# A change to a kernel

A Trainium2 kernel in raw Bass. Each change is traced through the code before it is run; then its result is given, and at the end why.

## The inputs

From the reference program:

~~~python
D_MODEL = 1024
BATCH = 1
SEQ = 512
DEPTH = 2
GRID_W = 64
N_HEADS = 16
N_KV_HEADS = 4
HEAD_DIM = D_MODEL // N_HEADS
GROUP = N_HEADS // N_KV_HEADS
Q_BLOCK = 128
ROPE_THETA = 10000.0
ATTN_QKV = N_HEADS * HEAD_DIM + 2 * N_KV_HEADS * HEAD_DIM
GLA_HEADS = 4
GLA_DK = D_MODEL // 2 // GLA_HEADS
GLA_DV = D_MODEL // GLA_HEADS
GLA_QK = GLA_HEADS * GLA_DK
GLA_V = GLA_HEADS * GLA_DV
GATE_RANK = 16
GATE_TAU = 16.0
GLA_CHUNK = 64
GLA_IN = 2 * GLA_QK + 2 * GLA_V + 2 * GATE_RANK
D_FF = 4 * D_MODEL
N_MIXERS = 2
N_ATTN = (DEPTH + 1) // 2
N_GLA = DEPTH // 2
EPS = 1e-6
DEPTH_2 = 1
CHUNK = 64
HEAD_DIM_2 = 64
A_HEADS = 4
A_LEFT_CHUNKS = 8
A_MAX_REL = 128
B_HEADS = 4
C_HEADS = 4
IDX_HEADS = 4
IDX_DIM = 64
TOPK_MAX = 256
N_BRANCH = 3
MIX_W = 256
D_FF_2 = 2816
CONV_W = 3
NEG = -1e30
N_IN = sum(COL_SIZES)
_drawn_inputs = setup_inputs
def setup_inputs(seed=0):
    out = dict(first_inputs(seed))
    for name, value in second_inputs(seed + 1).items():
        if name != "x":
            out[name + "_2"] = value
    return out
def setup_inputs(seed=0):
    import zlib
    import numpy as np
    out = dict(_drawn_inputs(seed))
    spreads = {}
    factors = {'attn_q_norm': 5.477,
     'attn_k_norm': 5.869,
     'b_ada_2': 2.711,
     'b_gate_2': 27.701,
     'rel_table_2': 4.588,
     'conv_b_2': 8.0,
     'gla_b_gate': 2.755}
    for name, (base, spread) in spreads.items():
        noise = np.random.default_rng([zlib.crc32(name.encode()), seed]).standard_normal(out[name].shape)
        drawn = base * np.exp(spread * noise) if base else spread * noise
        out[name] = __import__('jax').numpy.asarray(drawn.astype(out[name].dtype))
    for name, factor in factors.items():
        out[name] = (out[name] * factor).astype(out[name].dtype)
    return out
~~~

## The kernel

This version passes the check below. Parts that the changes do not touch are left out, as marked.

~~~python
from contextlib import ExitStack
import numpy as np
import concourse.bass as bass
import concourse.mybir as mybir
F32 = mybir.dt.float32
F32R = mybir.dt.float32r
ALU = mybir.AluOpType
ACT = mybir.ActivationFunctionType
AX = mybir.AxisListType.X
P = 128
S = 512
D = 1024
KT = D // P
TT = S // P
# ... lines 15 to 19 left out
MLP_UNITS = D_FF // 256
# ... lines 21 to 29 left out
N_QKV, N_PROJ, N_MLP, N_GLA, N_MIX, N_GATE = 6, 4, 2 * MLP_UNITS, 13, 10, 16
N_FFN = 3 * FFN_UNITS
B_QKV = 0
B_WO0 = B_QKV + N_QKV
B_MLP0 = B_WO0 + N_PROJ
# ... lines 35 to 44 left out
PRM = {}
# ... lines 46 to 52 left out
IDENT, HALVES, ROT_A, ROT_B, CAUSAL, ADMIT = (P * i for i in range(6))
RESET = 6 * P
N_CON = RESET + S
def build(nc, xT_d, wb_d, ada_d, prm_d, con_d, rope_d, gup_d, rel_d, sel_d, out_d):
    with ExitStack() as ctx:
        def sb(name, shape, dt=F32, scope=ctx):
            return scope.enter_context(nc.sbuf_tensor(name, shape, dt))
        def sem(name):
            return ctx.enter_context(nc.semaphore(name))
        x = sb("x", [P, KT, S])
        h_hi = sb("h_hi", [P, KT, S], F32R)
        h_lo = sb("h_lo", [P, KT, S], F32R)
# ... lines 65 to 70 left out
        modT = sb("modT", [P, 48])
        gain2 = sb("gain2", [P, 4, KT])
        sq = sb("sq", [P, 2, 1024])
        rstd = sb("rstd", [P, S])
        cact = sb("cact", [P, KT])
        identr = sb("identr", [P, P], F32R)
        ps = ctx.enter_context(nc.psum_tensor("ps", [P, 8, S], F32))
        trow = sq[:].rearrange("p a (b s) -> p (a b) s", s=S)
        def pc(name, i=0, n=1):
            return prm[:, PRM[name] + i:PRM[name] + i + n]
        def mat(at):
            return con[:, at:at + P]
        def scoped(specs):
            with ExitStack() as scope:
                return {n: sb(n, s, d, scope) for n, s, d in specs}
# ... lines 86 to 101 stand in the diff
        with ExitStack() as scope:
            gl = {n: sb(n, s, F32, scope) for n, s in [
                ("g_q", [P, 2, GLA_H, S]), ("g_k", [P, 2, GLA_H, S]), ("g_v", [P, TT, D]), ("g_r", [P, KT, S]),
                ("g_a", [P, 2, TT, P]), ("g_dec", [P, 2, GLA_H, NCH]), ("g_tot", [P, GLA_H, NCH])]}
            with ExitStack() as s2:
                gl.update({n: sb(n, s, F32, s2) for n, s in [
                    ("g_x", [P, GLA_H, S]), ("g_t", [P, GLA_H, S]), ("g_z", [32, S]), ("g_up", [32, 2, S])]})
            with ExitStack() as s2:
                gl.update({n: sb(n, s, F32, s2) for n, s in [
                    ("g_s", [P, 2, NCH, GLA_DV]), ("g_kd", [P, 2, S]), ("g_kt", [P, 2, TT, P])]})
        with ExitStack() as scope:
            mx = {n: sb(n, s, d, scope) for n, s, d in [("x_yhi", [P, 6, S], F32R), ("x_ylo", [P, 6, S], F32R)]}
            with ExitStack() as s2:
                mx.update({n: sb(n, s, d, s2) for n, s, d in [
# ... lines 116 to 143 left out
        x_in = [sem(f"x_in{c}") for c in range(4)]
        prm_in, con_in, rope_in, rope2_in, gup_in = map(sem, ("prm_in", "con_in", "rope_in", "rope2_in", "gup_in"))
        ones_set, ident_set = sem("ones_set"), sem("ident_set")
        w_in = [sem("w_in0"), sem("w_in1")]
        hi_done, split_done = sem("hi_done"), sem("split_done")
        block_done = sem("block_done")
        n_sq, n_ssq, n_std = sem("n_sq"), sem("n_ssq"), sem("n_std")
        n_row, n_hi, n_app = sem("n_row"), sem("n_hi"), sem("n_app")
        chain = sem("dve_chain")
        achain = sem("act_chain")
        out_st = sem("out_st")
# ... lines 155 to 163 left out
        def split_hi(act, b, slot):
            act.wait_ge(w_in[slot], _land(b, slot))
            if not (isinstance(b, int) and b < 2):
                act.wait_ge(block_done, b - 1)
            act.activation(w_hi[:, slot], w_raw[:, slot], ACT.Copy).then_inc(hi_done, 1)
        def _land(b, slot):
            return 16 * (b // 2 + 1) if isinstance(b, int) else (b - slot) * 8 + 16
        def split_lo(dve, b, slot):
            dve.wait_ge(hi_done, b + 1)
            dve.tensor_tensor(w_lo[:, slot], w_raw[:, slot], w_hi[:, slot].bitcast(F32), ALU.subtract).then_inc(split_done, 1)
        def quarter_hi(act, b, slot, i):
            if i == 0:
                act.wait_ge(w_in[slot], _land(b, slot))
                act.wait_ge(block_done, b - 1)
            w = slice(512 * i, 512 * i + 512)
            ins = act.activation(w_hi[:, slot, w], w_raw[:, slot, w], ACT.Copy)
            if i == 3:
                ins.then_inc(hi_done, 1)
        def quarter_lo(dve, b, slot, i):
            if i == 0:
                dve.wait_ge(hi_done, b + 1)
            w = slice(512 * i, 512 * i + 512)
            ins = dve.tensor_tensor(w_lo[:, slot, w], w_raw[:, slot, w], w_hi[:, slot, w].bitcast(F32), ALU.subtract)
            if i == 3:
                ins.then_inc(split_done, 1)
        def next_hi(act, b, slot):
            if not (isinstance(b, int) and b >= N_BLOCKS):
                split_hi(act, b, slot)
        def next_lo(dve, b, slot):
            if not (isinstance(b, int) and b >= N_BLOCKS):
                split_lo(dve, b, slot)
        def three(pe, out, w, h, start, stop):
            pe.matmul(out, w[0], h[0], start=start, stop=False)
            pe.matmul(out, w[0], h[1], start=False, stop=False)
            return pe.matmul(out, w[1], h[0], start=False, stop=stop)
        def wtile(slot, at):
            return w_hi[:, slot, at:at + P], w_lo[:, slot, at:at + P]
        def pe_block(pe, b, slot, hh, pair, rows=None, ntiles=2, each=None, tiles=range(KT)):
            pe.wait_ge(split_done, b + 1)
            for k in tiles:
                if rows is not None:
                    pe.wait_ge(n_app, rows + k + 1)
                if each is not None:
                    each(k)
                for n in range(ntiles):
                    last = three(pe, ps[:, 2 * pair + n, :], wtile(slot, k * 256 + n * P),
                                 (hh[0][:, k, :], hh[1][:, k, :]), k == 0, k == KT - 1)
            return last.then_inc(block_done, 1) if KT - 1 in tiles else last
        def pe_token_block(pe, b, slot, pair, width=256, count=True, after=None):
            pe.wait_ge(split_done, b + 1)
            for t in range(TT):
                out = ps[:, 2 * pair + t // 2, (t % 2) * 256:(t % 2) * 256 + width]
                for k in range(KT):
                    rows = slice(t * P, (t + 1) * P)
                    w = slice(k * 256, k * 256 + width)
                    pe.matmul(out, h_hi[:, k, rows], w_hi[:, slot, w], start=k == 0, stop=False)
                    pe.matmul(out, h_lo[:, k, rows], w_hi[:, slot, w], start=False, stop=False)
                    last = pe.matmul(out, h_hi[:, k, rows], w_lo[:, slot, w], start=False, stop=k == KT - 1)
                if after is not None and t < TT - 1:
                    after(t)
            return last.then_inc(block_done, 1) if count else last
        def pair_(i):
            return ps[:, 2 * i:2 * i + 2, :]
        HH = (h_hi, h_lo)
# ... lines 228 to 257 left out
        def dve_norm_h(dve, n, m, gain, shift=None):
            dve_rstd(dve, n)
            for k in range(KT + 1):
                if k < KT:
                    if k >= 4:
                        dve.wait_ge(n_app, 8 * n + k - 3)
                    dve.scalar_tensor_tensor(out=trow[:, k % 4], in0=x[:, k, :], scalar=gain[:, k:k + 1], in1=rstd[:],
                                             op0=ALU.mult, op1=ALU.mult).then_inc(n_row, 1)
                if k >= 1:
# ... lines 267 to 269 left out
                    hi = h_hi[:, i, :].bitcast(F32)
                    if shift is None:
                        dve.tensor_tensor(h_lo[:, i, :], trow[:, i % 4], hi, ALU.subtract).then_inc(n_app, 1)
                    else:
                        dve.scalar_tensor_tensor(out=h_lo[:, i, :], in0=trow[:, i % 4], scalar=shift[:, i:i + 1], in1=hi,
                                                 op0=ALU.add, op1=ALU.subtract).then_inc(n_app, 1)
        def dve_norm_x(dve, n, gain):
            dve_rstd(dve, n)
            for k in range(KT):
                dve.scalar_tensor_tensor(out=x[:, k, :], in0=x[:, k, :], scalar=gain[:, k:k + 1], in1=rstd[:],
                                         op0=ALU.mult, op1=ALU.mult).then_inc(n_app, 1)
        def dve_norm_add(dve, n, gain):
            dve_rstd(dve, n)
            for k in range(KT + 1):
                if k < KT:
                    if k >= 4:
                        dve.wait_ge(n_app, 8 * n + k - 3)
                    dve.scalar_tensor_tensor(out=trow[:, k % 4], in0=y[:, k, :], scalar=gain[:, k:k + 1], in1=rstd[:],
                                             op0=ALU.mult, op1=ALU.mult).then_inc(y_row, 1)
                if k >= 1:
                    i = k - 1
                    dve.wait_ge(y_row, 8 * ynorms[n] + i + 1)
                    dve.tensor_tensor(x[:, i, :], x[:, i, :], trow[:, i % 4], ALU.add).then_inc(n_app, 1)
        y_row = sem("y_row")
        ynorms = {6: 0, 8: 1}
        proj_ev = sem("proj_ev")
        def proj_pair(i, j):
            return 3 if i < 2 and j == 0 else j % 2
        def pe_proj(pe, i, b0, hh, n, bank, each, tiles=range(KT)):
# ... lines 299 to 315 left out
        def dve_proj(dve, i, b0, dst, add):
            for j in range(4):
                b = b0 + j
                dve.wait_ge(block_done, b + 1)
                d = dst[:, 2 * j:2 * j + 2, :]
                if add:
                    dve.tensor_tensor(d, d, pair_(proj_pair(i, j)), ALU.add).then_inc(proj_ev, 1)
                else:
                    dve.tensor_copy(d, pair_(proj_pair(i, j))).then_inc(proj_ev, 1)
                if j < 3:
                    next_lo(dve, b + 2, b % 2)
        class Attention:
            def __init__(self, name, heads, causal, wide, nmax, total, rinv, ph, pl, th, tl):
                self.heads, self.causal, self.wide = heads, causal, wide
                self.nmax, self.total, self.rinv, self.ph, self.pl, self.th, self.tl = nmax, total, rinv, ph, pl, th, tl
                self.n = TT * heads
                self.S, self.top, self.exp, self.ri, self.hi, self.lo, self.T, self.th_c, self.tl_c, self.PV, self.oh, self.ol = (
                    sem(name + k) for k in ("_scores", "_max", "_exp", "_rinv", "_p_hi", "_p_lo", "_turned", "_t_hi", "_t_lo", "_pv", "_o_hi", "_o_lo"))
            def part(self, ap, u):
                n = self.tiles(u) * P
                return ap[:, u % 2 * 3 * P:u % 2 * 3 * P + n] if self.causal else ap[:, u % 2, 0:n]
            def tiles(self, u):
                return u % TT + 1 if self.causal else TT
# ... lines 339 to 341 left out
        def turned_places(A, th, u):
            qt, n = u % TT, A.tiles(u)
            if A.wide:
                return [(th[:, (u // TT) % 2, :, qt * P:(qt + 1) * P], 0, n)]
            if qt < 2:
                return [(th[:, (0, P)[qt]:(P, 3 * P)[qt]].rearrange("p (c q) -> p c q", q=P), 0, n)]
            body = th[:, 3 * P:9 * P].rearrange("p (c q) -> p c q", q=2 * P)[:, :, (qt - 2) * P:(qt - 1) * P]
            return [(body, 0, 3)] + ([(th[:, 9 * P:10 * P].rearrange("p (c q) -> p c q", q=P), 3, 1)] if qt == 3 else [])
        def wait_turned(engine, A, u):
            head, qt = divmod(u, TT)
            if A.wide and qt == 0 and head >= 2:
                engine.wait_ge(A.PV, TT * (head - 1))
            if A.causal and head >= 1:
                engine.wait_ge(A.PV, 2 * head + qt // 2 - 1)
        def pe_attend(pe, A, u0, u1, operands, values_of, first, second=None, third=None, fill=None):
            def scores(u):
                head, qt = divmod(u, TT)
# ... lines 359 to 365 stand in the diff
                three(pe, ps[:, 6 + u % 2, 0:nk], (qh[r, q], ql[r, q]), (kh[r, 0:nk], kl[r, 0:nk]), True, True).then_inc(A.S, 1)
            def turn(u):
                pe.wait_ge(A.lo, u + 1)
                if u >= 2:
                    pe.wait_ge(A.th_c, u - 1)
                    pe.wait_ge(A.tl_c, u - 1)
                for src, bank in ((A.ph, 2), (A.pl, 4)):
                    for c in range(A.tiles(u)):
                        w = slice(c * P, (c + 1) * P)
                        last = pe.transpose(ps[:, bank + u % 2, w].bitcast(F32R), A.part(src, u)[:, w], identr[:])
                last.then_inc(A.T, 1)
            def values(u):
                head, c = divmod(u, TT)
                if u == u0 + (0 if A.wide else 1) and third is not None:
                    third()
                if c < 2 and head >= 2:
                    pe.wait_ge(A.ol, head - 1)
                if A.wide:
                    if c == 0:
                        pe.wait_ge(A.th_c, TT * head + TT)
                        pe.wait_ge(A.tl_c, TT * head + TT)
                    last = three(pe, ps[:, head % 2, :], values_of(head, c), (A.th[:, head % 2, c, :], A.tl[:, head % 2, c, :]),
                                 c == 0, c == TT - 1)
                else:
                    pe.wait_ge(A.th_c, u + 1)
                    pe.wait_ge(A.tl_c, u + 1)
                    for k in range(c + 1):
                        at, n = pair_block(c // 2, k)
                        last = three(pe, ps[:, head % 2, (c + 1) * P - n:(c + 1) * P], values_of(head, k),
                                     (A.th[:, at:at + n], A.tl[:, at:at + n]), k == 0, k == c)
                last.then_inc(A.PV, 1)
# ... lines 397 to 408 left out
        def act_attend(act, A, u0, u1, source, dst, beside=None):
            def probs(u):
                act.wait_ge(A.top, u + 1)
                if u >= 3 and not A.causal:
                    act.wait_ge(A.lo, u - 2)
                n = A.tiles(u) * P
                act.activation(p_s[:, u % 3, 0:n], source(u), ACT.Exp, bias=A.nmax[:, u:u + 1],
                               accum_out=A.total[:, u:u + 1]).then_inc(A.exp, 1)
            def hi(u):
# ... lines 418 to 421 left out
                act.activation(A.part(A.ph, u), p_s[:, u % 3, 0:n], ACT.Copy, scale=A.rinv[:, u:u + 1]).then_inc(A.hi, 1)
            def turned(u):
                act.wait_ge(A.T, u + 1)
                wait_turned(act, A, u)
                src = ps[:, 2 + u % 2, :].rearrange("p (c q) -> p c q", q=P)
                for dst_, c, n in turned_places(A, A.th, u):
                    ins = act.activation(dst_, src[:, c:c + n, :], ACT.Copy)
                ins.then_inc(A.th_c, 1)
                if A.causal:
                    src = ps[:, 4 + u % 2, :].rearrange("p (c q) -> p c q", q=P)
                    for dst_, c, n in turned_places(A, A.tl, u):
                        ins = act.activation(dst_, src[:, c:c + n, :], ACT.Copy)
                    ins.then_inc(A.tl_c, 1)
            def out(head):
                r = slice(64 * (head % 2), 64 * (head % 2) + 64)
                act.wait_ge(A.PV, (TT if A.wide else 2) * (head + 1))
                act.activation(dst(head)[0][r], ps[r, head % 2, :], ACT.Copy).then_inc(A.oh, 1)
# ... lines 439 to 450 left out
        def dve_attend(dve, A, u0, u1, top, dst, beside=None):
            def rinv(u):
                dve.wait_ge(A.exp, u + 1)
                dve.reciprocal(A.rinv[:, u:u + 1], A.total[:, u:u + 1]).then_inc(A.ri, 1)
            def lo(u):
                dve.wait_ge(A.hi, u + 1)
# ... lines 457 to 460 left out
                dve.scalar_tensor_tensor(out=A.part(A.pl, u), in0=p_s[:, u % 3, 0:n], scalar=A.rinv[:, u:u + 1],
                                         in1=A.part(A.ph, u).bitcast(F32), op0=ALU.mult, op1=ALU.subtract).then_inc(A.lo, 1)
            def turned(u):
                if A.causal:
                    return
                dve.wait_ge(A.T, u + 1)
                wait_turned(dve, A, u)
                src = ps[:, 4 + u % 2, :].rearrange("p (c q) -> p c q", q=P)
                for dst_, c, n in turned_places(A, A.tl, u):
                    ins = dve.tensor_copy(dst_, src[:, c:c + n, :])
                ins.then_inc(A.tl_c, 1)
            def out(head):
                r = slice(64 * (head % 2), 64 * (head % 2) + 64)
                dve.wait_ge(A.oh, head + 1)
                hi, low = dst(head)
                dve.tensor_tensor(low[r], ps[r, head % 2, :], hi[r].bitcast(F32), ALU.subtract).then_inc(A.ol, 1)
            lag = 10 if A.wide else 7
            for s in range(u0, u1 + lag):
                if u0 <= s - 2 < u1:
                    lo(s - 2)
                if u0 <= s - 1 < u1:
                    rinv(s - 1)
                if s < u1:
                    top(s)
                if u0 <= s - 4 < u1:
                    turned(s - 4)
                if u0 <= s - lag < u1 and (s - lag) % TT == TT - 1:
# ... lines 488 to 498 stand in the diff
                if a == 0:
                    pe.wait_ge(con_in, 16)
                pe.wait_ge(a_raw, a + 1)
                if a >= 1:
                    pe.wait_ge(a_rows, a)
                for i in range(2):
                    pe.matmul(ps[:, 4 + i, :], mat(HALVES), at_["a_sq"][:, a % 2, i * S:(i + 1) * S], start=True, stop=True)
                for i in range(2):
                    last = pe.matmul(ps[:, 6 + i, :], mat(ROT_A), at_["a_g"][:, a % 2, i * S:(i + 1) * S], start=True, stop=True)
                last.then_inc(a_aux, 1)
            for j in range(N_QKV):
                b = B_QKV + j
# ... lines 511 to 533 stand in the diff
                act.wait_ge(a_aux, a + 1)
                if a >= 1:
                    act.wait_ge(a_rows, a)
                alink(act, act.activation(two(at_["a_rs"][:]), ps[:, 4:6, :], ACT.Ln, bias=pc("eps"), scale=1.0 / HD))
                act.activation(at_["a_rs"][:], at_["a_rs"][:], ACT.Exp, scale=-0.5).then_inc(a_rs, 1)
# ... lines 539 to 566 stand in the diff
                dve.wait_ge(a_aux, a + 1)
# ... lines 568 to 574 stand in the diff
                    ins = dve.tensor_tensor(at_["a_rot"][:, i * S:(i + 1) * S], ps[:, 6 + i, :], at_["a_sin"][:], ALU.mult)
                link(dve, ins)
                link(dve, dve.tensor_tensor(at_["a_rot"][:], at_["a_rot"][:], at_["a_g"][:, a % 2], ALU.add))
                dve.wait_ge(a_rs, a + 1)
# ... lines 579 to 604 stand in the diff
            if not (isinstance(u, int) and u < 2):
                pe.wait_ge(m_relu, c - 1)
            pe_block(pe, b, slot, HH, par, rows=rows)
        def mlp_out(pe, i, u, par, b, slot, after=None):
            c = MLP_UNITS * i + u
            pe.wait_ge(m_lo, c + 1)
            pe.wait_ge(split_done, b + 1)
            for q in range(4):
                if not (isinstance(u, int) and u == 0 and q < 2):
                    pe.wait_ge(m_add, 4 * c + q - 1)
                for k in range(2):
                    for n in range(2):
                        last = three(pe, ps[:, 4 + 2 * (q % 2) + n, :], wtile(slot, k * 1024 + (2 * q + n) * P),
                                     (ml["m_hi"][:, par, k, :], ml["m_lo"][:, par, k, :]), k == 0, k == 1)
                last.then_inc(m_out if q < 3 else block_done, 1)
                if after is not None:
                    after(q)
        def mlp_pe(pe, i, b0, n, after_norm=None):
            mlp_in(pe, i, 0, 0, b0, b0 % 2, rows=8 * (n - 1))
            def turn(it):
                for d in (1, 2):
                    mlp_in(pe, i, it * 2 + d, d % 2, it * 4 + (b0 + 2 * d - 1), (b0 + 1) % 2)
                    mlp_out(pe, i, it * 2 + (d - 1), (d - 1) % 2, it * 4 + (b0 + 2 * d), b0 % 2)
# ... lines 628 to 633 left out
            def after(q):
# ... lines 635 to 639 left out
        def mlp_act_in(act, i, u, par, b, slot, more=True):
            c = MLP_UNITS * i + u
            act.wait_ge(block_done, b + 1)
            if not (isinstance(u, int) and i == 0 and u < 2):
                act.wait_ge(m_lo, c - 1)
            act.activation(ml["m_r"][:, par].rearrange("p (a s) -> p a s", a=2), pair_(par), ACT.Relu).then_inc(m_relu, 1)
            split_hi(act, b + 2, slot)
            act.wait_ge(m_sq, c + 1)
            act.activation(ml["m_hi"][:, par], ml["m_r"][:, par].rearrange("p (a s) -> p a s", a=2), ACT.Copy).then_inc(m_hi, 1)
            if more:
                split_hi(act, b + 3, 1 - slot)
        def mlp_act(act, i, b0, n):
            mlp_act_in(act, i, 0, 0, b0, b0 % 2, more=False)
            def turn(it):
                for d in (1, 2):
                    mlp_act_in(act, i, it * 2 + d, d % 2, it * 4 + (b0 + 2 * d - 1), (b0 + 1) % 2)
# ... lines 656 to 664 left out
        def mlp_dve_add(dve, i, u, q, b):
# ... lines 666 to 668 left out
            else:
                dve.wait_ge(block_done, b + 1)
# ... lines 671 to 673 left out
            dve.tensor_tensor(xd, xd, pair_(2 + q % 2), ALU.add).then_inc(m_add, 1)
        def mlp_dve_in(dve, i, u, par, b, slot, prev=True):
# ... lines 676 to 678 left out
            dve.tensor_tensor(r, r, r, ALU.mult).then_inc(m_sq, 1)
# ... lines 680 to 685 left out
            dve.tensor_tensor(ml["m_lo"][:, par], r.rearrange("p (a s) -> p a s", a=2), ml["m_hi"][:, par].bitcast(F32),
                              ALU.subtract).then_inc(m_lo, 1)
# ... lines 688 to 691 left out
        def mlp_dve(dve, i, b0):
            mlp_dve_in(dve, i, 0, 0, b0, b0 % 2, prev=False)
            def turn(it):
                for d in (1, 2):
                    mlp_dve_in(dve, i, it * 2 + d, d % 2, it * 4 + (b0 + 2 * d - 1), (b0 + 1) % 2)
# ... lines 697 to 704 left out
        g_ev, g_ev2, g_log, g_xr, g_x2, g_b, g_e1, g_e2, g_qk = map(sem, (
# ... lines 706 to 798 left out
        def gla_act(act, b0):
# ... lines 800 to 817 left out
            def turned(h):
                for d in range(2):
                    act.wait_ge(g_kT, 2 * h + d + 1)
                    if h >= 1:
                        act.wait_ge(g_ckv, 4 * h)
                    act.activation(gl["g_kt"][:, d], ps[:, half_of(h) + 2 * d + 1, :].rearrange("p (t k) -> p t k", t=TT), ACT.Copy).then_inc(g_kc, 1)
# ... lines 824 to 866 left out
        def gla_dve(dve, b0):
# ... lines 868 to 941 left out
            def root(h):
                dve.wait_ge(g_rt, h + 1)
                for i in range(2):
                    if h == 0 and i == 0:
                        dve.wait_ge(n_app, 24)
                    ins = dve.scalar_tensor_tensor(out=sq[:, 1, i * S:(i + 1) * S], in0=ps[:, half_of(h) + i, :], scalar=pc("out_g", i),
                                                   in1=rstd[:], op0=ALU.mult, op1=ALU.mult)
                ins.then_inc(g_or, 1)
# ... lines 950 to 979 left out
        ada_in, ada_row, ada_used, ada_sum, mod_set = [sem("ada_in0"), sem("ada_in1")], sem("ada_row"), sem("ada_used"), sem("ada_sum"), sem("mod_set")
        c_set, ada_acc_s = sem("c_set"), sem("ada_acc_s")
# ... lines 982 to 1020 left out
        X = Attention("x", 12, True, False, mx["x_nmax"], mx["x_sum"], mx["x_rinv"], mx["x_ph"], mx["x_pl"], mx["x_th"], mx["x_tl"])
# ... lines 1022 to 1157 left out
        def mix_dve(dve, b0):
            def tokens(i, n0, n1):
                return pair_(i).rearrange("p a (b n) -> p (a b) n", n=256)[:, :, n0:n1]
            def rope(a):
# ... lines 1162 to 1171 left out
                dst = mx["x_qi"][:] if a == 1 else two(mx["x_rot"][:])
                dve.tensor_tensor(dst, two(mx["x_rot"][:]), two(mx["x_g"][:]), ALU.add).then_inc(x_rot, 1)
                dve.wait_ge(x_rot, a + 1)
                if a != 1:
# ... lines 1176 to 1178 left out
                    hi, lo, n = (mx["c_kh"], mx["c_kl"], 1) if a == 0 else (mx["c_qh"], mx["c_ql"], 2)
# ... lines 1180 to 1194 left out
            def top_k(r0, r1):
                for r in range(r0, r1):
                    at = [0, 0]
# ... lines 1198 to 1209 left out
            def top(u):
                head, qt = divmod(u, TT)
# ... lines 1212 to 1314 left out
        def merge_act(act, b0):
            for p in range(4):
                for br in range(3):
# ... lines 1318 to 1321 left out
                    for n in range(2):
                        ins = act.activation(mx["x_gate"][:, br, n * S:(n + 1) * S], ps[:, 2 * gate_pair(p, br) + n, :], ACT.Sigmoid,
                                             bias=pc("b_gate", 8 * br + 2 * p + n))
# ... lines 1325 to 1358 left out
        def ffn_up(pe, u, b, slot, rows=None):
# ... lines 1360 to 1363 left out
        def ffn_down(pe, u, b, slot, after=None):
# ... lines 1365 to 1380 left out
        def ffn_pe(pe, b0, n):
# ... lines 1382 to 1391 left out
            ffn_down(pe, FFN_UNITS - 1, b0 + 3 * FFN_UNITS - 1, (b0 + 3 * FFN_UNITS - 1) % 2,
                     after=lambda q: pe_ssq(pe, n, q - 2, 2) if q >= 2 else None)
            pe_ssq(pe, n, 2, 2)
            pe_ssq(pe, n, 3, 2)
        def ffn_act(act, b0, n):
            def unit(u, b, d, first=False, last=False):
# ... lines 1398 to 1403 left out
                for i in range(2):
                    ins = act.activation(ff["f_c"][:, p_, i * S:(i + 1) * S], ps[:, i, :], ACT.Identity,
                                         bias=ff["f_prm"][:, p_, 4 * i + 3:4 * i + 4], scale=ff["f_prm"][:, p_, 4 * i + 2:4 * i + 3])
# ... lines 1407 to 1425 left out
        def ffn_dve(dve, b0):
            def params(u, d):
                at = PRM["conv"]
                src = prm[:, at + 8 * u:at + 8 * u + 8] if isinstance(u, int) else prm[:, bass.ds(u * 8 + at, 8)]
                dve.tensor_scalar(ff["f_prm"][:, d % 2, :], src, 1.0, None, ALU.mult).then_inc(f_pr, 1)
            def add(u, q, b):
# ... lines 1432 to 1438 left out
                dve.tensor_tensor(yd, yd, pair_(2 + q % 2), ALU.add).then_inc(f_add, 1)
            def unit(u, b, d, first=False, last=False):
# ... lines 1441 to 1454 left out
                dve.wait_ge(block_done, b + 2)
# ... lines 1456 to 1458 left out
                dve.tensor_tensor(two(ff["f_r"][:, p_]), two(ff["f_c"][:, p_]), pair_(1), ALU.mult).then_inc(f_gm, 1)
# ... lines 1460 to 1466 left out
                dve.tensor_tensor(ff["f_lo"][:, p_], two(ff["f_r"][:, p_]), ff["f_hi"][:, p_].bitcast(F32), ALU.subtract).then_inc(f_ls, 1)
# ... lines 1468 to 1495 left out
def program(nc, block, e):
# ... lines 1497 to 1500 left out
    def _(sp):
# ... lines 1502 to 1508 left out
        sp.dma_start(e["at_"]["a_cos"][:], e["rope_d"][0]).then_inc(e["rope_in"], 16)
        sp.dma_start(e["at_"]["a_sin"][:], e["rope_d"][1]).then_inc(e["rope_in"], 16)
# ... lines 1511 to 1529 left out
        sp.dma_start(e["mx"]["x_bias"][:], e["rel_d"]).then_inc(e["bias_in"], 16)
        sp.dma_start(e["con"][0:4, RESET:RESET + 4 * P], e["sel_d"]).then_inc(e["sel_in"], 16)
        loads(B_MIX + 2, B_FFN + 2)
        loads(B_FFN + 2, N_BLOCKS)
        od = out_d.rearrange("(k p) s -> p k s", p=P)
        for j in range(4):
            sp.wait_ge(e["n_app"], 8 * 8 + 2 * j + 2)
            sp.dma_start(od[:, 2 * j:2 * j + 2, :], x[:, 2 * j:2 * j + 2, :]).then_inc(e["out_st"], 16)
        sp.wait_ge(e["out_st"], 64)
# ... lines 1539 to 1545 stand in the diff
        e["ada_pool"](pool, 1)
    @block.scalar
    def _(act):
        act.wait_ge(e["prm_in"], 16)
        act.activation(e["cact"][:], e["pc"]("c", 0, 8), ACT.Silu).then_inc(e["c_set"], 1)
        act.preload_act_table_set("natural_log_exp_and_others")
        for j in range(4):
            act.wait_ge(e["x_in"][j], 16)
# ... lines 1554 to 1558 left out
        e["act_proj"](act, 0, B_WO0, 1, x, 6)
# ... lines 1560 to 1581 left out
    def _(dve):
# ... lines 1583 to 1588 left out
        dve.tensor_copy(e["identr"][:], e["mat"](IDENT)).then_inc(e["ident_set"], 1)
# ... lines 1590 to 1606 left out
        e["dve_proj"](dve, 2, B_WOUT, e["y"], False)
        e["dve_norm_add"](dve, 6, e["gain2"][:, 1])
        e["split_lo"](dve, B_FFN + 1, (B_FFN + 1) % 2)
        e["dve_norm_h"](dve, 7, 5, e["gain2"][:, 2], shift(1))
        e["ffn_dve"](dve, B_FFN)
        e["dve_norm_add"](dve, 8, e["gain2"][:, 3])
    @block.tensor
    def _(pe):
# ... lines 1615 to 1621 stand in the diff
        e["pe_proj"](pe, 1, B_WO1, e["HH"], 3, 6, lambda k: pe.wait_ge(e["g_ol"], k + 1))
        e["mlp_pe"](pe, 1, B_MLP1, 4)
        e["ada_pe"](pe, 1)
        e["pe_sums"](pe, 5, 2)
        e["mix_pe"](pe, B_MIX)
        e["merge_pe"](pe, B_GATE)
        pe.wait_ge(e["t_use"], 12)
        e["pe_proj"](pe, 2, B_WOUT, (e["mx"]["x_mhi"], e["mx"]["x_mlo"]), 6, 6, lambda k: pe.wait_ge(e["t_lo"], k // 2 + 1))
        e["pe_sums"](pe, 7, 2)
        e["ffn_pe"](pe, B_FFN, 8)
def pack_block(w):
    return w.reshape(KT, P, 256).transpose(1, 0, 2).reshape(P, 2048)
# ... lines 1634 to 1639 left out
def weight_blocks(i):
    out = []
    cols = lambda w, order=None: [pack_block(w[:, 256 * j:256 * j + 256]) for j in range(w.shape[1] // 256)]
# ... lines 1643 to 1695 left out
    for at, half in ((ROT_A, 16), (ROT_B, 32)):
# ... lines 1697 to 1705 left out
def rope_tables():
# ... lines 1707 to 1709 left out
    inv = theta ** (-np.arange(0, 32, 2, dtype=f) / f(32))
# ... lines 1711 to 1740 left out
~~~

## The check

Each version is built for the chip and then run in the instruction-level simulator with its race detector on. The run must end, and the outputs must be finite and agree with the reference within bounds. A version can fail by a data race, a semaphore race, a deadlock, NaN or inf, wrong values, a read of memory that it has not written, or a refusal by the build. The simulator fills memory that was never written with NaN and refuses most reads of bytes that still belong to an earlier tile.

## Change 1, to the kernel above

~~~diff
--- before.py
+++ after.py
@@ -86,16 +86,14 @@
         p_s = trow[:, 0:3]
         with ExitStack() as scope:
             at_ = {n: sb(n, s, d, scope) for n, s, d in [
-                ("a_kh", [P, 2, S], F32R), ("a_kl", [P, 2, S], F32R), ("a_qh", [P, 8, S], F32R), ("a_ql", [P, 8, S], F32R),
-                ("a_vh", [P, TT, 256], F32R), ("a_vl", [P, TT, 256], F32R),
-                ("a_ph", [P, 2, S], F32R), ("a_pl", [P, 2, S], F32R),
-                ("a_nmax", [P, 64], F32), ("a_sum", [P, 64], F32), ("a_rinv", [P, 64], F32)]}
+                ("a_q2", [P, 16, S], F32R), ("a_kh", [P, 4, S], F32R), ("a_kl", [P, 4, S], F32R),
+                ("a_vh", [P, TT, 4, P], F32R), ("a_vl", [P, TT, 4, P], F32R), ("a_nmax", [P, 64], F32)]}
             with ExitStack() as s2:
                 at_.update({n: sb(n, s, F32, s2) for n, s in [
                     ("a_sq", [P, 2, 1024]), ("a_g", [P, 2, 1024]), ("a_rs", [P, 1024]), ("a_rot", [P, 1024]),
                     ("a_cos", [P, S]), ("a_sin", [P, S])]})
             with ExitStack() as s2:
-                at_.update({n: sb(n, s, F32R, s2) for n, s in [("a_th", [P, 2, TT, S]), ("a_tl", [P, 2, TT, S])]})
+                at_.update({n: sb(n, s, F32, s2) for n, s in [("a_o", [P, 2, S]), ("a_inv", [P, S])]})
         ml = scoped([
             ("m_hi", [P, 2, 2, S], F32R), ("m_lo", [P, 2, 2, S], F32R), ("m_r", [P, 2, 1024], F32),
             ("ada_w", [P, 2, 2048], F32), ("ada_t", [P, 2, 256], F32), ("ada_acc", [P, HALF_ADA, 256], F32)])
@@ -359,7 +357,7 @@
                 if u == u0:
                     first()
                 if u >= 2:
-                    pe.wait_ge(A.exp if not A.causal else A.top, u - 1)
+                    pe.wait_ge(A.top, u - 1)
                 r = slice(64 * (head % 2), 64 * (head % 2) + 64)
                 qh, ql, kh, kl = operands(head)
                 q, nk = slice(qt * P, (qt + 1) * P), A.tiles(u) * P
@@ -488,11 +486,25 @@
                     out((s - lag) // TT)
                 if beside is not None:
                     beside(s)
-        A1 = Attention("a", 16, False, True, at_["a_nmax"], at_["a_sum"], at_["a_rinv"], at_["a_ph"], at_["a_pl"], at_["a_th"], at_["a_tl"])
-        a_v_hi, a_v_lo, a_raw, a_aux, a_rs, a_rows, a_qhi, a_ready = map(sem, (
-            "a_v_hi", "a_v_lo", "a_raw", "a_aux", "a_rs_s", "a_rows", "a_qhi", "a_ready"))
+        a_raw, a_aux, a_rs, a_rows, a_qhi, a_ready, a_vset, a_v_hi, a_v_lo, a_dup = map(sem, (
+            "a_raw", "a_aux", "a_rs_s", "a_rows", "a_qhi", "a_ready", "a_vset", "a_v_hi", "a_v_lo", "a_dup"))
+        a_S, a_top, a_exp, a_T, a_th, a_tl, a_PV, a_ln, a_inv_s, a_on, a_oh, a_ol = map(sem, (
+            "a_scores", "a_max", "a_exp", "a_turned", "a_t_hi", "a_t_lo", "a_pv", "a_ln", "a_inv_s", "a_o_norm", "a_o_hi", "a_o_lo"))
         V_BLOCK = N_QKV - 1
         two = lambda ap: ap.rearrange("p (a s) -> p a s", a=2)
+        NU = 4 * 16
+        a_q2 = at_["a_q2"][:].rearrange("p (t r) s -> p t r s", r=2)
+        a_out = (a_q2[:, :, 0, :], a_q2[:, :, 1, :])
+        own = (slice(0, 64), slice(64, P))
+        A_LAG = 8
+        def a_pair(j):
+            return pair_((j + 1) % 2)
+        def kv_heads(name, r):
+            return at_[name][:].rearrange("p (g r) s -> p g r s", r=2)[:, :, r, :]
+        def v_heads(name, r):
+            return at_[name][:].rearrange("p t (g r) n -> p t g r n", r=2)[:, :, :, r, 64 * r:64 * r + 64]
+        def v_tokens(r):
+            return ps[:, 0:2, :].rearrange("p a (b g r d) -> p (a b) g r d", b=2, g=2, r=2)[:, :, :, r, :]
         def attn_pe(pe):
             def aux(j):
                 a = j
@@ -511,23 +523,59 @@
                 if j >= 2:
                     pe.wait_ge(a_raw, j - 1)
                 if j == V_BLOCK:
-                    pe_token_block(pe, b, b % 2, j % 2)
+                    pe_token_block(pe, b, b % 2, (j + 1) % 2, after=lambda t: aux(j - 1) if t == 1 else None)
                 else:
-                    pe_block(pe, b, b % 2, HH, j % 2, rows=0 if j == 0 else None)
-                if j >= 1:
-                    aux(j - 1)
-            pe.wait_ge(ident_set, 1)
-            pe.wait_ge(a_v_lo, 1)
-            pe.wait_ge(a_rows, V_BLOCK)
-            def operands(h):
-                if h == 4:
+                    pe_block(pe, b, b % 2, HH, (j + 1) % 2, rows=0 if j == 0 else None)
+                    if j >= 1:
+                        aux(j - 1)
+            def scores(u):
+                h, qt = divmod(u, TT)
+                if u == 0:
+                    pe.wait_ge(a_rs, V_BLOCK)
+                    pe.wait_ge(a_rows, V_BLOCK)
+                    pe.wait_ge(a_dup, 64)
+                    pe.wait_ge(a_ready, 2)
+                if u == 4 * TT:
                     pe.wait_ge(a_ready, V_BLOCK)
-                return at_["a_qh"][:, h // 2], at_["a_ql"][:, h // 2], at_["a_kh"][:, h // 8], at_["a_kl"][:, h // 8]
-            def project():
-                pe_block(pe, B_WO0, B_WO0 % 2, HH, proj_pair(0, 0), each=lambda k: pe.wait_ge(A1.ol, 2 * k + 2), tiles=range(KT - 1))
-            pe_attend(pe, A1, 0, A1.n, operands,
-                      lambda h, c: (at_["a_vh"][:, c, P * (h // 8):P * (h // 8) + P], at_["a_vl"][:, c, P * (h // 8):P * (h // 8) + P]),
-                      first=lambda: pe.wait_ge(a_ready, 2), fill=project)
+                if u >= 4:
+                    pe.wait_ge(a_exp, u - 3)
+                kv = 2 * (h // 8) + h % 2
+                q = at_["a_q2"][:, h, qt * P:(qt + 1) * P]
+                pe.matmul(ps[:, 4 + u % 4, :], q, at_["a_kh"][:, kv, :], start=True, stop=False)
+                pe.matmul(ps[:, 4 + u % 4, :], q, at_["a_kl"][:, kv, :], start=False, stop=True).then_inc(a_S, 1)
+            def turn(u):
+                pe.wait_ge(a_exp, u + 1)
+                if u >= 2:
+                    pe.wait_ge(a_tl, u - 1)
+                for c in range(TT):
+                    w = slice(c * P, (c + 1) * P)
+                    last = pe.transpose(ps[:, 2 + u % 2, w], trow[:, u % 4, w], mat(IDENT))
+                last.then_inc(a_T, 1)
+            def values(u):
+                h, c = divmod(u, TT)
+                if u == 0:
+                    pe.wait_ge(a_v_lo, 1)
+                if c == 0:
+                    pe.wait_ge(a_tl, TT * h + TT)
+                    if h >= 2:
+                        pe.wait_ge(a_on, h - 1)
+                kv = 2 * (h // 8) + h % 2
+                half = slice(TT * (h % 2), TT * (h % 2) + TT)
+                three(pe, ps[:, h % 2, :], (at_["a_vh"][:, c, kv, :], at_["a_vl"][:, c, kv, :]),
+                      (h_hi[:, half, :][:, c, :], h_lo[:, half, :][:, c, :]), c == 0, c == TT - 1).then_inc(a_PV, 1)
+            def project(tiles):
+                pe_block(pe, B_WO0, B_WO0 % 2, a_out, proj_pair(0, 0), each=lambda k: pe.wait_ge(a_ol, k + 1), tiles=tiles)
+            for s in range(NU + A_LAG):
+                if s < NU:
+                    scores(s)
+                if s == NU + 3:
+                    pe.wait_ge(a_exp, NU)
+                    project(range(2))
+                if s >= A_LAG:
+                    values(s - A_LAG)
+                if 0 <= s - 3 < NU:
+                    turn(s - 3)
+            project(range(2, KT - 1))
         def attn_act(act):
             def root(j):
                 a = j
@@ -539,28 +587,64 @@
             def q_hi(j):
                 a = j
                 act.wait_ge(a_rows, a + 1)
-                dst = at_["a_kh"][:] if a == 0 else at_["a_qh"][:, 2 * a - 2:2 * a]
-                act.activation(dst, two(at_["a_rot"][:]), ACT.Copy).then_inc(a_qhi, 1)
-            for j in range(N_QKV):
+                for r in range(2):
+                    dst = kv_heads("a_kh", r)[own[r]] if a == 0 else a_q2[own[r], 2 * a - 2:2 * a, r, :]
+                    act.activation(dst, two(at_["a_rot"][own[r]]), ACT.Copy).then_inc(a_qhi, 1)
+            def take_v():
+                act.wait_ge(block_done, B_QKV + V_BLOCK + 1)
+                act.wait_ge(a_vset, 2)
+                for r in range(2):
+                    act.activation(v_heads("a_vh", r), v_tokens(r), ACT.Copy).then_inc(a_v_hi, 1)
+            for j in range(V_BLOCK):
                 b = B_QKV + j
                 act.wait_ge(block_done, b + 1)
-                if j == V_BLOCK:
-                    act.activation(at_["a_vh"][:], ps[:, 2:4, :].rearrange("p a (b n) -> p (a b) n", n=256), ACT.Copy).then_inc(a_v_hi, 1)
-                else:
-                    a = j
-                    if a >= 2:
-                        act.wait_ge(a_aux, a - 1)
-                        act.wait_ge(a_ready, a - 1)
-                    act.activation(two(at_["a_sq"][:, a % 2]), pair_(j % 2), ACT.Square)
-                    act.activation(two(at_["a_g"][:, a % 2]), pair_(j % 2), ACT.Copy,
-                                   scale=pc("kg" if j == 0 else "qg")).then_inc(a_raw, 1)
-                if j < V_BLOCK:
-                    next_hi(act, b + 2, b % 2)
+                if j >= 2:
+                    act.wait_ge(a_aux, j - 1)
+                    act.wait_ge(a_ready, j - 1)
+                act.activation(two(at_["a_sq"][:, j % 2]), a_pair(j), ACT.Square)
+                act.activation(two(at_["a_g"][:, j % 2]), a_pair(j), ACT.Copy, scale=pc("kg" if j == 0 else "qg")).then_inc(a_raw, 1)
+                next_hi(act, b + 2, b % 2)
                 if j >= 1:
                     root(j - 1)
                     q_hi(j - 1)
-            act_attend(act, A1, 0, A1.n, lambda u: ps[:, 6 + u % 2, :], lambda h: (h_hi[:, h // 2], h_lo[:, h // 2]),
-                       lambda s: quarter_hi(act, B_WO0 + 1, (B_WO0 + 1) % 2, s - 6) if 6 <= s < 10 else None)
+            root(V_BLOCK - 1)
+            q_hi(V_BLOCK - 1)
+            def probs(u):
+                act.wait_ge(a_top, u // 2 + 1)
+                if u >= 4:
+                    act.wait_ge(a_T, u - 3)
+                act.activation(trow[:, u % 4], ps[:, 4 + u % 4, :], ACT.Exp, bias=at_["a_nmax"][:, u:u + 1]).then_inc(a_exp, 1)
+            def turned(u):
+                h, qt = divmod(u, TT)
+                act.wait_ge(a_T, u + 1)
+                if qt == 0 and h >= 2:
+                    act.wait_ge(a_PV, TT * (h - 1))
+                half = slice(TT * (h % 2), TT * (h % 2) + TT)
+                act.activation(h_hi[:, half, qt * P:(qt + 1) * P], ps[:, 2 + u % 2, :].rearrange("p (c q) -> p c q", q=P), ACT.Copy).then_inc(a_th, 1)
+            def inverse(h):
+                act.wait_ge(a_PV, TT * (h + 1))
+                if h >= 2:
+                    act.wait_ge(a_on, h - 1)
+                inv = at_["a_inv"][own[h % 2]]
+                act.activation(inv, ps[own[1 - h % 2], h % 2, :], ACT.Ln).then_inc(a_ln, 1)
+                act.wait_ge(a_ln, h + 1)
+                act.activation(inv, inv, ACT.Exp, scale=-1.0).then_inc(a_inv_s, 1)
+            def out_hi(t):
+                act.wait_ge(a_on, 2 * t + 2)
+                act.activation(a_q2[:, t, 0, :], at_["a_o"][:, t % 2, :], ACT.Copy).then_inc(a_oh, 1)
+            for s in range(NU + 15):
+                if 0 <= s - 4 < NU:
+                    turned(s - 4)
+                if 0 <= s - 2 < NU:
+                    probs(s - 2)
+                if s == 4:
+                    take_v()
+                if s >= 12 and s % TT == 0:
+                    inverse((s - 12) // TT)
+                if s >= 18 and s % 8 == 2:
+                    out_hi((s - 18) // 8)
+                if 6 <= s < 10:
+                    quarter_hi(act, B_WO0 + 1, (B_WO0 + 1) % 2, s - 6)
         def attn_dve(dve):
             def rope(j):
                 a = j
@@ -568,7 +652,7 @@
                 if a == 0:
                     dve.wait_ge(rope_in, 32)
                 if a >= 1:
-                    dve.wait_ge(a_qhi, a)
+                    dve.wait_ge(a_qhi, 2 * a)
                 for i in range(2):
                     g = at_["a_g"][:, a % 2, i * S:(i + 1) * S]
                     dve.tensor_tensor(g, g, at_["a_cos"][:], ALU.mult)
@@ -579,26 +663,65 @@
                 dve.scalar_tensor_tensor(out=at_["a_rot"][:], in0=at_["a_rot"][:], scalar=1.0 if j == 0 else HD ** -0.5,
                                          in1=at_["a_rs"][:], op0=ALU.mult, op1=ALU.mult).then_inc(a_rows, 1)
                 dve.wait_ge(a_rows, a + 1)
-                dve.wait_ge(a_qhi, a + 1)
-                hi = at_["a_kh"][:] if a == 0 else at_["a_qh"][:, 2 * a - 2:2 * a]
-                lo = at_["a_kl"][:] if a == 0 else at_["a_ql"][:, 2 * a - 2:2 * a]
-                dve.tensor_tensor(lo, two(at_["a_rot"][:]), hi.bitcast(F32), ALU.subtract).then_inc(a_ready, 1)
+                for r in range(2):
+                    dve.wait_ge(a_qhi, 2 * a + r + 1)
+                    rot = two(at_["a_rot"][own[r]])
+                    if a == 0:
+                        ins = dve.tensor_tensor(kv_heads("a_kl", r)[own[r]], rot, kv_heads("a_kh", r)[own[r]].bitcast(F32), ALU.subtract)
+                    else:
+                        at = slice(2 * a - 2, 2 * a)
+                        ins = dve.tensor_tensor(a_q2[own[1 - r], at, r, :], rot, a_q2[own[r], at, r, :].bitcast(F32), ALU.subtract)
+                ins.then_inc(a_ready, 1)
                 dve.wait_ge(a_ready, a + 1)
-            for j in range(N_QKV):
-                b = B_QKV + j
-                if j == V_BLOCK:
-                    dve.wait_ge(a_v_hi, 1)
-                    dve.tensor_tensor(at_["a_vl"][:], ps[:, 2:4, :].rearrange("p a (b n) -> p (a b) n", n=256),
-                                      at_["a_vh"][:].bitcast(F32), ALU.subtract).then_inc(a_v_lo, 1)
-                if j < V_BLOCK:
-                    next_lo(dve, b + 2, b % 2)
+            def take_v():
+                dve.wait_ge(a_vset, 2)
+                dve.wait_ge(a_v_hi, 2)
+                for r in range(2):
+                    ins = dve.tensor_tensor(v_heads("a_vl", r), v_tokens(r), v_heads("a_vh", r).bitcast(F32), ALU.subtract)
+                ins.then_inc(a_v_lo, 1)
+            for j in range(V_BLOCK):
+                next_lo(dve, B_QKV + j + 2, (B_QKV + j) % 2)
                 if j >= 1:
                     rope(j - 1)
+            rope(V_BLOCK - 1)
             def top(u):
-                dve.wait_ge(A1.S, u + 1)
-                dve.tensor_reduce(A1.nmax[:, u:u + 1], ps[:, 6 + u % 2, :], AX, ALU.max, negate=True).then_inc(A1.top, 1)
-            dve_attend(dve, A1, 0, A1.n, top, lambda h: (h_hi[:, h // 2], h_lo[:, h // 2]),
-                       lambda s: quarter_lo(dve, B_WO0 + 1, (B_WO0 + 1) % 2, s - 10) if 10 <= s < 14 else None)
+                dve.wait_ge(a_S, u + 2)
+                dve.tensor_reduce(at_["a_nmax"][:, u:u + 2], ps[:, 4 + u % 4:6 + u % 4, :], AX, ALU.max, negate=True).then_inc(a_top, 1)
+            def low(u):
+                h, qt = divmod(u, TT)
+                half = slice(TT * (h % 2), TT * (h % 2) + TT)
+                cols = slice(qt * P, (qt + 1) * P)
+                dve.wait_ge(a_th, u + 1)
+                dve.tensor_tensor(h_lo[:, half, cols], ps[:, 2 + u % 2, :].rearrange("p (c q) -> p c q", q=P),
+                                  h_hi[:, half, cols].bitcast(F32), ALU.subtract).then_inc(a_tl, 1)
+            def normed(h):
+                t, r = divmod(h, 2)
+                dve.wait_ge(a_inv_s, h + 1)
+                if t >= 2:
+                    dve.wait_ge(a_ol, t - 1)
+                dve.tensor_tensor(at_["a_o"][own[r], t % 2, :], ps[own[r], r, :], at_["a_inv"][own[r]], ALU.mult).then_inc(a_on, 1)
+            for s in range(NU + 14):
+                if s >= 2 and s % 2 == 0 and s - 2 < NU:
+                    top(s - 2)
+                if 0 <= s - 4 < NU:
+                    low(s - 4)
+                if s == 4:
+                    take_v()
+                if s >= 13 and s % TT == 1:
+                    normed((s - 13) // TT)
+                if 10 <= s < 14:
+                    quarter_lo(dve, B_WO0 + 1, (B_WO0 + 1) % 2, s - 10)
+        def attn_pool(pool):
+            for r in range(2):
+                pool.memset(at_["a_vh" if r == 0 else "a_vl"][:].bitcast(F32), 1.0 - r).then_inc(a_vset, 1)
+            pool.wait_ge(a_ready, 1)
+            for name in ("a_kh", "a_kl"):
+                for r in range(2):
+                    kv = kv_heads(name, r)
+                    pool.dma_start(kv[own[1 - r]], kv[own[r]]).then_inc(a_dup, 16)
+            for t in range(KT):
+                pool.wait_ge(a_oh, t + 1)
+                pool.tensor_tensor(a_q2[:, t, 1, :], at_["a_o"][:, t % 2, :], a_q2[:, t, 0, :].bitcast(F32), ALU.subtract).then_inc(a_ol, 1)
         m_relu, m_sq, m_hi, m_lo, m_out, m_add = map(sem, ("m_relu", "m_sq", "m_hi_s", "m_lo_s", "m_out", "m_add"))
         def mlp_in(pe, i, u, par, b, slot, rows=None):
             c = MLP_UNITS * i + u
@@ -1539,7 +1662,7 @@
     @block.gpsimd
     def _(pool):
         pool.memset(e["ones"][:], 1.0).then_inc(e["ones_set"], 1)
-        pool.wait_ge(e["A1"].ol, 16)
+        e["attn_pool"](pool)
         e["ada_pool"](pool, 0)
         e["gla_pool"](pool)
         pool.wait_ge(e["g_ol"], 8)
@@ -1615,7 +1738,7 @@
         pe.wait_ge(e["ones_set"], 1)
         e["pe_sums"](pe, 0, 2)
         e["attn_pe"](pe)
-        e["pe_proj"](pe, 0, B_WO0, e["HH"], 1, 6, lambda k: pe.wait_ge(e["A1"].ol, 2 * k + 2), tiles=(KT - 1,))
+        e["pe_proj"](pe, 0, B_WO0, e["a_out"], 1, 6, lambda k: pe.wait_ge(e["a_ol"], k + 1), tiles=(KT - 1,))
         e["mlp_pe"](pe, 0, B_MLP0, 2)
         e["ada_pe"](pe, 0)
         e["gla_pe"](pe, B_GLA, 16)
~~~

### Trace

1. The diff, in order.
- Tensors: `a_qh/a_ql` become `a_q2 [P,16,S]`. `a_kh/a_kl` grow to 4 heads and `a_vh/a_vl` to `[P,TT,4,P]`. `a_ph, a_pl, a_sum, a_rinv, a_th, a_tl` go; `a_o` and `a_inv` take the second inner scope.
- `pe_attend`: the non-causal wait choice is dropped; X is causal.
- `A1` goes. New semaphores `a_S … a_ol`, `a_vset`, `a_dup`; `NU = 4 * 16`, `A_LAG = 8`; `a_pair(j)` swaps the projection pairs.
- `attn_pe`: `aux(4)` sits inside the V block; own `scores/turn/values/project`.
- `attn_act`, `attn_dve`: own loops over `NU + 15` and `NU + 14`.
- `attn_pool`: memsets, four DMAs, the low output parts.
- `program`: the pool's wait on `A1.ol` becomes `attn_pool`; `pe_proj` 0 reads `a_out`.

2. Does the stacked query compute the same product? `a_q2[own[r], t, r]` gets hi from ACT, and `a_q2[own[1-r], t, r]` gets lo from DVE. With K present in both halves, two matmuls over 128 rows give (qhi+qlo)(kh+kl). The kv index `2*(h//8)+h%2` matches the old tile `h//8`, rows `64*(h%2)`. The DVE inputs both start in quadrant `own[r]`, so the two-quadrant input hazard does not arise. The arithmetic is sound.

3. K duplication: `pool.wait_ge(a_ready, 1)`, then 4 DMAs add 64, and `scores(0)` waits `a_dup` 64, the full total. `a_ready` 1 follows DVE's waits on `a_qhi` 1 and 2, so the hi halves have landed. These are F32R copies issued from GpSimd; a float32r destination counts as a cast, which the Trainium skill's page "DMA: Bandwidth & Descriptors" allows only on that path. Legal.

4. V: block j=5 uses pair (5+1)%2 = 0, banks 0 and 1. `v_tokens` reads `ps[:, 0:2]`, where 512 = 2·2·2·64. The memsets give 1.0 in `a_vh` and 0 in `a_vl`, and both `take_v` functions wait `a_vset` 2. `values(0)` waits `a_v_lo` 1, so banks 0 and 1 are read before they are overwritten. The ones columns yield row sums in `ps[own[1-r]]`, which `inverse` reads.

5. Banks and the ramp. j=0 now writes banks 2,3; its first matmul waits `n_app` 1, which follows the use of `rstd`. `aux(4)` in the V block needs `a_raw` 5 and `a_rows` 4; rope(3) supplies the latter from aux(3), issued earlier. `scores(0)` waits `a_rs` 5 (banks 4,5 read) and `a_rows` 5 (banks 6,7 read). No cycle at the start.

6. First trips of the main loops. PE s=0..3 issues scores 0..3, then turn(0) waiting `a_exp` 1. DVE s=2: top(0) waits `a_S` 2. ACT s=2: probs(0) waits `a_top` 1. DVE s=4: top(2) waits `a_S` 4, then low(0) waits `a_th` 1, then `take_v` waits `a_v_hi` 2. ACT s=4: turned(0), probs(2), `take_v`. PE s=6: turn(3) waits `a_tl` 2, given by DVE low(1) at s=5. PE s=8: values(0) waits `a_tl` 4, given by low(3) at s=7. These advance.

7. Middle, s=36. Scores(36) writes bank 4 after `a_exp` 33, so probs(32) is done, and top(32) before it. Probs(34) waits `a_T` 31, so slot 34%4=2 of `trow` was last read by turn(30). Values(28), head 7, c=0, waits `a_tl` 32 and `a_on` 6, so the last reader of bank 1 (head 5) is finished. Sound.

8. The tail on PE. `for s in range(NU + A_LAG)` is s=0..71, and `values(s - A_LAG)` runs u=0..63. Each values call increments `a_PV` once, so the final value is 64. `project(range(2))` waits `a_exp` 64 before writing banks 6,7. Turn stops at u=63.

9. The tail on ACT. `for s in range(NU + 15)` is range(79), s=0..78. `if s >= 12 and s % TT == 0: inverse((s - 12) // TT)` with TT=4 gives s=12 → 0, …, s=72 → 15, s=76 → 16. Is there a guard against head 16? The parts above it test `< NU`; this line has no upper test. `out_hi` ends properly: s=74 → 7, and the next would be s=82.

10. So `inverse(16)` issues `act.wait_ge(a_PV, TT * (h + 1))`, that is a wait for 68. `a_PV` is a fresh semaphore incremented only in `values`, 64 times. Nothing printed can lift it to 68, and the name did not exist for the passing code. ACT stops there for good.

11. DVE alike: `range(NU + 14)` is s=0..77. `s >= 13 and s % TT == 1` gives 73 → 15 and 77 → 16. `normed(16)` waits `a_inv_s` 17, which only the stuck `inverse(16)` would supply. DVE stops before its `dve_proj`. Neither extra call indexes out of range (`t % 2`, `own[0]`), so tracing would not reject it.

12. Could PE still finish? `out_hi(7)` at ACT s=74 precedes the stop, so the pool reaches `a_ol` 8 and PE can complete block B_WO0. Its results need `dve_proj` after the stuck DVE wait, so `proj_ev` never moves and the output stores' waits on `n_app` are never met.

13. Remaining place: lifetime of `a_q2`. It occupies bytes 0..32767 of the scope. In the later `ml` scope `m_hi, m_lo, m_r` take 24576 bytes and `ada_w` 24576..40959, so its slot 0 covers `a_q2` tiles t=6,7. If the allocator restacks the scopes and `ada_pool` issues its load directly after `attn_pool`, the load could land while PE projects from those tiles. `ada_pool`'s body and the SP lines are left out, so this race stays possible, not shown.

14. Weighing: the over-long loops are certain on every schedule. ACT waits for `a_PV` 68 against a total of 64, and DVE waits for `a_inv_s` 17 against 16. The `ada_w` overlap depends on unseen lines. The forecast is a hang at the end of attention, with a race on `a_q2` as the lesser alternative.

Verdict before the run: it deadlocks (chance of passing: 3 in 100).

### Result

The version failed with a data race.

~~~text
RaceCondition: Single-core race (core 0)
WRITE(ada_w) without proper synchronization with prior op READ(a_q2) which is PE instruction #982, but this WRITE is only synchronized with PE instructions through #952. The current op is SDMA packets on SWDGE queue 0 (qPoolDynamic) engines 0,1,2,3,4,5,6,7,8,9,10,11,12,13,14,15 (#4 on engine 0).
Prior Instruction I-7088 :  PE Matmult out=[dt.float32@ps_set+3584:[[4096, 128], [1, 512]]] in=[dt.float32r@a_q2_set+6144:[[8192, 128], [1, 512]], dt.float32r@w_lo_set+1664:[[4096, 128], [1, 128]]] start_tensor_calc=False stop_tensor_calc=False tile_size=(128, 128) tile_position=(0, 0) 
Current Instruction I-272 :  PL DMACopy wait:S[c_set]>=1 out=[dt.float32@ada_w_set:[[4096, 128], [1, 2048]]] in=[dt.float32@in_ada_set:[[2048, 128], [1, 2048]]] queue=qPoolDynamic mode=Copy oob_is_err=True cce_op=AluOpType.bypass single_packet=False ant_dge_precooked=False  update:S[ada_in0]+=16
~~~

## Trying a fix

Step 13 found it: I-7088, PE #982, reads `a_q2`+6144 (tile 6), while I-272 fills `ada_w` with PE synchronized only through #952. The pool must wait for all four projection blocks, `block_done` 10. Steps 9 to 11 name a second fault, head 16, cured by shorter ranges.

~~~diff
--- before.py
+++ after.py
@@ -633,5 +633,5 @@
                 act.wait_ge(a_on, 2 * t + 2)
                 act.activation(a_q2[:, t, 0, :], at_["a_o"][:, t % 2, :], ACT.Copy).then_inc(a_oh, 1)
-            for s in range(NU + 15):
+            for s in range(NU + 11):
                 if 0 <= s - 4 < NU:
                     turned(s - 4)
@@ -701,5 +701,5 @@
                     dve.wait_ge(a_ol, t - 1)
                 dve.tensor_tensor(at_["a_o"][own[r], t % 2, :], ps[own[r], r, :], at_["a_inv"][own[r]], ALU.mult).then_inc(a_on, 1)
-            for s in range(NU + 14):
+            for s in range(NU + 10):
                 if s >= 2 and s % 2 == 0 and s - 2 < NU:
                     top(s - 2)
@@ -1664,4 +1664,5 @@
         pool.memset(e["ones"][:], 1.0).then_inc(e["ones_set"], 1)
         e["attn_pool"](pool)
+        pool.wait_ge(e["block_done"], B_WO0 + N_PROJ)
         e["ada_pool"](pool, 0)
         e["gla_pool"](pool)
~~~

Count 10 of `block_done` follows the last PE read of `a_q2`, and the pool has already given `a_ol` 8, so PE can reach it. ACT now ends at s=74 with `out_hi(7)`, DVE at s=73 with `normed(15)`; no head 16 is asked for. The risks are a left-out line that needs the first `ada_w` load earlier, which is unlikely, and another overlap or a numerical error hidden behind the race. Chance of passing: 80 in 100.

The patched version passed the check.

The run confirms that the race is gone and that the patched version ends with right values; it was not run on a chip. The wait cures the fault, and gives up the overlap of the first `ada_w` load with the four projection blocks. No run tested the wait or the two shorter ranges alone, so the hang at head 16 rests on the recount. That count 10 follows the last read of `a_q2` rests partly on the left-out body of `pe_proj`.

## Why change 1 failed

A write into reused bytes must be ordered after their earlier readers; the message and the code give the rule. Before the change projection read `h_hi/h_lo`, and the bytes under slot 0 belonged to `a_ql`, last read by scores before `A1.ol` 16. A chip could be harmed: nothing orders the reads of tiles 6 and 7 against the load, nor those of the later projection blocks, which likely read the same tiles.

The trace in hindsight. Steps 13 and 14 went wrong. Step 13 computed the overlap correctly, then left it "possible, not shown", and step 14 ranked it below the hang. The removed `pool.wait_ge(e["A1"].ol, 16)` stood directly before `ada_pool`, and the last wait of its replacement, for `a_oh` 8, proves that the last high output part was made, and PE's work only through values(63). Against `pe_proj(pe, 0, B_WO0, e["a_out"], ...)`, that wait plainly orders none of the projection reads that follow values(63). Step 14 also assumed that a certain hang comes first. A stall at head 16 stops neither the pool nor PE's tile reads, as step 12 itself showed, so the race is met earlier.

The hang of steps 9 to 11 recounts correctly.

To carry over. When a change makes a later phase read a tensor in a scoped region, recheck that the wait guarding the region's next writer covers that new last reader. When a hang and a race are both found, ask whether the race's accesses run before the stall.
